# A change to a kernel

A Trainium2 kernel in Tile. Each change is traced through the code before it is run; then its result is given, and at the end why.

## The inputs

From the reference program:

~~~python
D_MODEL = 1024
BATCH = 1
SEQ = 128
DEPTH = 1
DEC_BATCH = 1
DEC_SEQ = 2048
PAST_LEN = 128
GRID_W = 64
W_BR = 512
N_BRANCH = 3
H_A = 4
DK = 128
DV = 128
CONV_K = 3
DELTA_CHUNK = 64
G_B = 4
CH_B = W_BR // G_B
CHUNK_B = 128
G_C = 4
CH_C = W_BR // G_C
N_IN = 3 * W_BR + 4 * H_A + 6 * W_BR + N_BRANCH * D_MODEL
EPS = 1e-6
kernel_name = 'hybrid_delta_sgu_fourier_flow_step'
_drawn_inputs = setup_inputs
def setup_inputs(seed: int = 0) -> dict:
    key = jax.random.key(seed)
    ks = jax.random.split(key, 24)
    nrm = lambda k, s: jax.random.normal(k, s, jnp.float32)
    dt = jnp.exp(jax.random.uniform(ks[8], (DEPTH, 2, H_A), jnp.float32) * (np.log(0.1) - np.log(0.001)) + np.log(0.001))
    return {
        'x_prompt': nrm(ks[0], (BATCH, SEQ, D_MODEL)),
        'x_sample': nrm(ks[1], (DEC_BATCH, DEC_SEQ, D_MODEL)),
        'state_delta': 0.5 * nrm(ks[2], (DEC_BATCH, DEPTH, 2, H_A, DK, DV)),
        'c': nrm(ks[3], (DEC_BATCH, D_MODEL)),
        'c_ctx': nrm(ks[4], (D_MODEL,)),
        'ln_g': 1.0 + 0.05 * nrm(ks[5], (DEPTH, D_MODEL)),
        'w_ada': 0.5 * D_MODEL ** -0.5 * nrm(ks[6], (DEPTH, D_MODEL, 3 * D_MODEL)),
        'b_ada': 0.02 * nrm(ks[7], (DEPTH, 3 * D_MODEL)),
        'w_in': D_MODEL ** -0.5 * nrm(ks[9], (DEPTH, D_MODEL, N_IN)),
        'conv_w': CONV_K ** -0.5 * nrm(ks[10], (DEPTH, CONV_K, 3 * W_BR)),
        'a_log': jnp.log(jax.random.uniform(ks[11], (DEPTH, 2, H_A), jnp.float32, 1.0, 16.0)),
        'dt_bias': dt + jnp.log(-jnp.expm1(-dt)),
        'o_norm_g': 1.0 + 0.05 * nrm(ks[12], (DEPTH, DV)),
        'sgu_norm_g': 1.0 + 0.05 * nrm(ks[13], (DEPTH, W_BR)),
        'w_spatial': CHUNK_B ** -0.5 * nrm(ks[14], (DEPTH, G_B, CHUNK_B, CHUNK_B)),
        'b_spatial': 1.0 + 0.02 * nrm(ks[15], (DEPTH, G_B, CHUNK_B)),
        'w_branch': W_BR ** -0.5 * nrm(ks[16], (DEPTH, N_BRANCH, W_BR, D_MODEL)),
        'w_out': D_MODEL ** -0.5 * nrm(ks[17], (DEPTH, D_MODEL, D_MODEL)),
        'final_g': 1.0 + 0.05 * nrm(ks[18], (D_MODEL,)),
    }
def setup_inputs(seed=0):
    import zlib
    import numpy as np
    out = dict(_drawn_inputs(seed))
    spreads = {}
    factors = {'state_delta': 4.312, 'o_norm_g': 8.0, 'sgu_norm_g': 8.0, 'b_spatial': 8.0}
    for name, (base, spread) in spreads.items():
        noise = np.random.default_rng([zlib.crc32(name.encode()), seed]).standard_normal(out[name].shape)
        drawn = base * np.exp(spread * noise) if base else spread * noise
        out[name] = __import__('jax').numpy.asarray(drawn.astype(out[name].dtype))
    for name, factor in factors.items():
        out[name] = (out[name] * factor).astype(out[name].dtype)
    return out
~~~

## The kernel

This version passes the check below. Parts that the changes do not touch are left out, as marked.

~~~python
import math
from contextlib import ExitStack
import numpy as np
import concourse.bass as bass
import concourse.tile as tile
from concourse import mybir
from concourse._compat import with_exitstack
F32 = mybir.dt.float32
F16 = mybir.dt.float16
I32 = mybir.dt.int32
BF16 = mybir.dt.bfloat16
AF = mybir.ActivationFunctionType
# ... lines 13 to 16 left out
P = 128
# ... lines 18 to 34 left out
QUADS = [(0, 512, 512, 0), (1024, 1536, 512, 512), (2048, 2112, 64, 1024)]
# ... lines 36 to 50 left out
def _const_array():
# ... lines 52 to 71 left out
    for n_, (kind, k) in enumerate(planes):
# ... lines 73 to 86 left out
    def bd(ms):
        m = np.zeros((P, P))
        for n_, x in enumerate(ms):
# ... lines 90 to 96 left out
    c32 = np.ascontiguousarray(np.concatenate([out[n_] for n_, _ in _CONSTS], 1).astype(np.float32))
# ... lines 98 to 132 left out
class _W:
    pass
class _InTurn:
# ... lines 136 to 146 left out
    def queued(self):
        e = self.engine.engine
        newest = next((i for i in reversed(self.tc.nc.cur_bb.bb.instructions) if i.engine == e), None)
        return ExitStack() if newest is None else self.tc.issue_after(newest)
@with_exitstack
def hybrid_flow_kernel(ctx: ExitStack, tc: tile.TileContext, x_prompt, x_sample, state_delta, c, c_ctx, w_ada,
# ... lines 153 to 158 left out
    def nm(s):
        uid[0] += 1
        return f"{s}_{uid[0]}"
    def pool(stack, name, bufs, **kw):
        return stack.enter_context(tc.tile_pool(name=name, bufs=bufs, **kw))
    def sb(pl, shape, tag, dt=F32, bufs=None):
        kw = {} if bufs is None else {"bufs": bufs}
        return pl.tile(list(shape), dt, tag=tag, name=nm(tag), **kw)
    cp = pool(ctx, "cp", 1)
    xnp = pool(ctx, "xnp", 1)
    wp = pool(ctx, "wp", 2)
    drp = pool(ctx, "drp", 1, space=DRAM)
    ps_mm = pool(ctx, "ps_mm", 3, space=PSUM)
# ... lines 172 to 174 left out
    ep = pool(ctx, "ep", 2)
# ... lines 176 to 214 left out
        n_ = t.shape[-1] // 4
# ... lines 216 to 230 left out
        st = sb(wp, [P, nkt, cols], "wst" if cols == P else tag + "st", bufs=2 if cols == P else 1)
# ... lines 232 to 234 left out
    def converting(w, st, nkt, cols=P, hi=None, lo=None, tag="w", bufs=5, nth=0):
# ... lines 236 to 252 left out
        if isx is None:
            w.own = inv
# ... lines 255 to 259 left out
    def convert(st, nkt, *args, **kw):
        w = _W()
        for _ in converting(w, st, nkt, *args, **kw):
            pass
# ... lines 264 to 266 left out
    def gemm_T(ps, w, c0, rh, rl, nkt=KT, start=True, stop=True):
        for k in range(nkt):
# ... lines 269 to 271 left out
            if k % 2:
                pace.part(rh.shape[-1] / 400)
# ... lines 274 to 283 left out
    for i, (n_, g) in enumerate(_blocks()):
        if n_ == C_G:
            break
        wlist.append((w_blk[i], KT, "z" if n_ == C_ZA else "v" if n_ == C_V else "w", 4))
        if n_ >= C_G:
            n_ = (n_ - C_G) // D
            wlist.append((w_brb[n_, g], 4, "b", 2, n_ * KT + g))
# ... lines 291 to 293 left out
    def read_next(p_=None):
        if p_ is not None:
            st = sb(p_, [P, D], "ab", bufs=7).rearrange("p (k c) -> p k c", k=KT)
            load(st, wlist[len(wread)][0].rearrange("p (k c) -> p k c", k=KT))
            wread.append(st)
        elif len(wread) < min(len(wdone) - len(wsteps) + 2, len(wlist)):
            src, nkt, tag, bufs = wlist[len(wread)][0:4]
            wread.append(read_w(src, nkt))
    def begin():
# ... lines 303 to 307 left out
        wdone.append(_W())
        wsteps.append(converting(wdone[i], wread[i], wlist[i][1], tag=wlist[i][2], bufs=wlist[i][3], nth=(wlist[i] + (0,))[4]))
        return True
    def weight_step():
# ... lines 312 to 315 left out
        if wsteps or begin():
            if next(wsteps[0], 1):
                wsteps.pop(0)
                wlate[0] = 2
    def fetch(upto):
        goal[0] = max(goal[0], min(upto, len(wlist)))
# ... lines 322 to 332 left out
    class Pace:
        def __init__(self):
            self.gen, self.acc, self.quota, self.fine, self.given = None, 0.0, 1.0, False, 0.0
        def start(self, gen, quota):
            self.gen, self.acc, self.quota = gen, 0.0, quota
# ... lines 338 to 345 left out
        def steps(self, us):
            self.acc += us
            while self.gen is not None and self.acc >= self.quota:
                self.acc -= self.quota
                if next(self.gen, 0) == 0:
                    self.gen = None
        def drain(self):
            while self.gen is not None:
                if next(self.gen, 0) == 0:
                    self.gen = None
    pace = Pace()
# ... lines 357 to 364 left out
    convw = lambda j, ct: pc[:, 8 + j * 12 + ct:8 + j * 12 + ct + 1]
# ... lines 366 to 374 left out
    def ada_sum(acc, st, ks, fresh=True):
        for i, k in enumerate(ks):
# ... lines 377 to 385 left out
    def row_blocks(t0, tn):
        xs = []
        for j in range(tn // P):
            xs.append(sb(p0p, [P, D], "ab", bufs=7))
# ... lines 390 to 399 left out
        n_ = xss.shape[-1]
# ... lines 401 to 404 left out
        n_ = rs.shape[-1]
# ... lines 406 to 454 left out
        out, n_ = (ms, 4) if i else (sh, 6)
# ... lines 456 to 468 left out
    p_ = block_pair(0)
# ... lines 470 to 472 left out
    adr = row_copy(p_)
# ... lines 474 to 479 left out
    p_ = block_pair(2)
# ... lines 481 to 485 left out
    adr = row_copy(p_)
# ... lines 487 to 492 left out
    p_ = block_pair(4)
    fetch(2)
    while begin():
        pass
    step0, step1 = [lambda w_=w_: next(w_, 0) for w_ in wsteps[:2]]
    step0()
    adr = row_copy(p_)
# ... lines 500 to 507 left out
    p_ = block_pair(8)
# ... lines 509 to 511 left out
    adr = row_copy(p_)
# ... lines 513 to 515 left out
    p_ = block_pair(10)
# ... lines 517 to 520 left out
    adr = row_copy(p_)
# ... lines 522 to 546 left out
    def silu_za(ti, gs, mid=None):
        t0, tn = TBS[ti]
# ... lines 549 to 554 left out
        for i, phase in enumerate(phases):
# ... lines 556 to 562 left out
    def finish(ti, gs, pss):
        t0, tn = TBS[ti]
        for g, ps in zip(gs, pss):
            sg = sb(ep, [P, tn], "sg", bufs=4)
            A.activation(sg, ps, AF.Sigmoid, scale=zaw[g].inv)
            V.scalar_tensor_tensor(sg, ps, zaw[g].inv, sg, ALU.mult, ALU.mult)
            if szlate:
                SY.dma_start(*szlate.pop())
            szlate.append((szD[g, :, t0:t0 + tn], sg))
# ... lines 572 to 578 left out
    for ti, (t0, tn) in enumerate(TBS):
# ... lines 580 to 591 left out
        for k in range(KT):
            x, hi, _ = part_of(k)
# ... lines 594 to 597 left out
            if ti == 0 and k == 1:
                for w in wdone[:2]:
                    V.tensor_mul(w.inv, w.own, isx)
            if k == 3 and late is not None:
                finish(*late)
        if ti == 0:
            fetch(4)
            while begin():
                pass
            two = wsteps[:]
            for w in two:
                next(w)
            zaw.extend(wdone[:4])
            wnext[0] = 4
            for k in range(KT):
                if k == 3:
                    for w in two:
                        next(w)
                if k < 6:
                    low(k)
            def others():
                for w in two:
                    next(w)
                low(6)
                low(7)
                for w in two:
                    next(w, 0)
# ... lines 625 to 664 left out
    SY.dma_start(*szlate.pop())
# ... lines 666 to 684 left out
    v4.extend(sb(v4p, [P, 4, KT, P], n_, F16) for n_ in ("v4hi", "v4lo"))
    a1 = ExitStack()
    a1p = pool(a1, "a1p", 2)
    def decays():
# ... lines 689 to 707 left out
        blob = sb(dq, [P, 2, WB], "tok").rearrange("p d x -> p (d x)")
# ... lines 709 to 712 left out
        dtb = sb(a1p, [P, 2, H], "dtb", bufs=1)
        al = sb(a1p, [P, 2, H], "al", bufs=1)
# ... lines 715 to 748 left out
        V.tensor_scalar(flat(neg), flat(eg), -1.0 / FS, None, ALU.mult)
        yield 1
        gamR = dram("gamR", [2, NCH * H, P])
        for d in range(2):
            pt = bank(ps_d, [HN, P])
            PE.transpose(pt, flat(gam)[:, d * HN:(d + 1) * HN], ident)
            gr = sb(a1p, [HN, P], "gr", bufs=1)
            V.tensor_copy(gr, pt)
            SY.dma_start(gamR[d], gr)
        negs = cst[:, _COFF["neg_f"][0]:_COFF["neg_b"][1]].rearrange("p (d o i) -> p d o i", d=2, o=1).to_broadcast([P, 2, H, P])
        def rows_of(t):
            if t % 5 in (0, 1):
                row = sb(dq, [P, 2, WB], "dc", bufs=2)
            elif t % 5 == 2:
                row = sb(dq, [P, 1024], "E").rearrange("p (d x) -> p d x", d=2)
            else:
                if t % 5 == 3:
                    xb[0] = sb(dq, [P, 2048], "XB")
                row = xb[0][:, (t % 5 - 3) * 1024:(t % 5 - 2) * 1024].rearrange("p (d x) -> p d x", d=2)
            row = row.rearrange("p d (h i) -> p d h i", h=H)
            for d in range(2):
                SY.dma_start(row[:, d], gamR[d, t * H:(t + 1) * H, :].rearrange("h (o i) -> o h i", o=1).to_broadcast([P, H, P]))
            return row
        def flush(t, row):
            A.activation(row, row, AF.Exp)
            A.dma_start(decD[t], row.rearrange("p d h i -> p d (h i)"))
        xb = [None]
        ready = [rows_of(t) for t in range(3)]
        yield 1
        last = None
        for t in range(NCH):
            if t + 3 < NCH:
                ready.append(rows_of(t + 3))
            row = ready[t]
            g4 = gam[:, :, t, :].rearrange("p d (h o) -> p d h o", o=1).to_broadcast([P, 2, H, P])
            V.tensor_tensor(row, row, g4, ALU.subtract)
            V.tensor_tensor(row, row, negs, ALU.min)
            yield 1
            if last is not None:
                flush(*last)
            last = (t, row)
            yield 1
        flush(*last)
        yield 1
    def as_pair(hi, lo, src, s):
        made = A.activation(hi, src, AF.Copy, scale=s)
        V.scalar_tensor_tensor(lo, src, s, hi, ALU.mult, ALU.subtract)
        return made
    x2 = (xh, xl)
    sD = [dram(f"s{p_}", [P, 4, 2, 4, cn], F16) for p_, (_, _, cn, _) in enumerate(QUADS)]
    tD = dram("tw", [4, P, 4, 2 * 4 * P], F16)
# ... lines 800 to 807 stand in the diff
                for on, f, kk, ts in ((G, f21, k, b), (V, f11, k, a), (G, f22, k + 4, b), (G, f12, k + 4, a)):
                    on.tensor_tensor(f, xh[:, kk, ts], xl[:, kk, ts], ALU.add)
                yield 1
                V.tensor_tensor(f22, f21, f22, ALU.add)
                G.tensor_tensor(f21, f11, f21, ALU.subtract)
                yield 1
                V.tensor_tensor(f11, f22, f11, ALU.subtract)
                V.tensor_tensor(f12, f12, f11, ALU.subtract)
                for i, f in enumerate((f22, f11, f21, f12)):
                    st = sb(ep, [P, 2, cn], "st", F16, bufs=3)
                    A.copy(st[:, 0], f)
# ... lines 819 to 828 stand in the diff
            raw = sb(a1p, [P, LP], "raw")
            G.memset(raw[:, 0:1], 0.0)
            G.memset(raw[:, NS + 1:NS + 3], 0.0)
            G.memset(raw[:, LP - 1:LP], 0.0)
            for t0, tn in TBS:
                flip[0] ^= 1
                ps = bank(ps_d if flip[0] else ps_mm, [P, tn])
                gemm_T(ps, w, 0, xh[:, :, t0:t0 + tn], xl[:, :, t0:t0 + tn])
                o = t0 + 1 if t0 < NS else t0 + 3
# ... lines 838 to 847 stand in the diff
            V.scalar_tensor_tensor(y, raw[:, 2:LP], convw(2, ct), y, ALU.mult, ALU.add)
            for c0 in range(0, LP - 2, CQ):
                c1 = min(c0 + CQ, LP - 2)
                A.activation(raw[:, 1 + c0:1 + c1], y[:, c0:c1], AF.Sigmoid)
                G.tensor_tensor(y[:, c0:c1], y[:, c0:c1], raw[:, 1 + c0:1 + c1], ALU.mult)
            G.dma_start(qkvD[ct], y)
            if ct < 4 or ct > 7:
                A.activation(raw[:, 1:LP - 1], y, AF.Square, accum_out=vqs[:, ct:ct + 1])
    wsn = sb(ep, [P, WB], "st", bufs=3).rearrange("p (g q) -> p g q", g=4)
# ... lines 857 to 864 stand in the diff
    kvD = [dram(f"kv{t}", [P, 2, WB]) for t in range(NCH)]
    nD = [[dram(f"n{d}_{t}", [P, 2, WB], F16) for t in range(NCH)] for d in range(2)]
    qkD = [[dram(f"qk{d}_{t}", [P, 2, WB], F16) for t in range(NCH)] for d in range(2)]
    ofD = [dram(f"of{t}", [P, WB]) for t in range(NCH)]
    obD = [dram(f"br{n}", [4, P, NTOK]) for n in range(3)]
    oss = [sb(cp, [P, 20], f"oss{n}") for n in range(3)]
    GROUPS = [[16], list(range(0, 4)), list(range(4, 8)), list(range(8, 12)), list(range(12, 16))]
    ndD = [dram(f"nd{g}", [2, len(ts), H, P, 32]) for g, ts in enumerate(GROUPS)]
    eD = [dram(f"ei{g}", [2, 32, len(ts), H * 512], F16) for g, ts in enumerate(GROUPS)]
    hs = lambda h: slice(h * P, (h + 1) * P)
    def chunk_off(t):
        return t * P if t < 16 else NS + 2
    def bc(col, n):
        return col.rearrange("p (h o) -> p h o", o=1).to_broadcast([P, H, n])
    d2 = pool(dl, "dqc", 1, side="right")
    def rows(part, t):
        x = sb(d2, [P, H, P], "kq" if part else "qr", bufs=3 if part else 2)
        SY.dma_start(x, qkvD[part * 4:part * 4 + 4, :, chunk_off(t):chunk_off(t) + P].rearrange("h p t -> p h t"))
        return x
    owed = []
    def late(pairs=(), made=None):
        while owed and (made is None or len(owed) > 1):
            with tc.issue_after((made or owed[-1][1]).ins):
                for dst, src in owed.pop(0)[0]:
                    A.dma_start(dst, src)
        if made is not None:
            owed.append((list(pairs), made))
            with tc.issue_after(made.ins):
                if extra:
                    A.dma_start(*extra.pop(0))
    extra = []
    def prep(g, ci, t, nxt, held):
        tok = sb(dq, [P, 2, WB], "tok")
        ss = sb(dq, [P, 2, H], "ss2", bufs=2)
        cur = dict(held)
        def turned(part):
            ps = bank(ps_d, [P, WB])
            for h in range(H):
                PE.transpose(ps[:, hs(h)], cur[part][:, h, :], ident)
            return ps
        def norm(ps, i):
            sq = sb(dq, [P, WB], "sq")
            for h in range(H):
                A.activation(sq[:, hs(h)], ps[:, hs(h)], AF.Square, accum_out=ss[:, i, h:h + 1])
            V.tensor_scalar(ss[:, i, :], ss[:, i, :], EPS, None, ALU.add)
            G.tensor_tensor(ss[:, i, :], ss[:, i, :], mhalf.to_broadcast([P, H]), ALU.pow)
        def more(key, make):
            if nxt is not None:
                held[key] = make()
        more(1, lambda: rows(1, nxt))
# ... lines 915 to 923 left out
        qr = cur[0].rearrange("p h x -> p (h x)")
# ... lines 925 to 938 left out
        dc = cur["dc"]
# ... lines 940 to 970 left out
        dc = sb(dq, [P, 2, WB], "dc", bufs=2)
        SY.dma_start(dc, decD[t])
        return dc
    def base_inverse(g):
# ... lines 975 to 978 left out
        E = sb(dq, [P, 1024], "E")
# ... lines 980 to 985 left out
        for _ in range(8):
# ... lines 987 to 1018 left out
    def level(d, t):
# ... lines 1020 to 1024 left out
        b0 = a0 = d
        if len(wide) < 2:
            wide.append([zeroed(2 * H * P, f"R16{k}"), zeroed(2 * H * 64, f"T16{k}"), d])
# ... lines 1028 to 1042 left out
        first, second = slice(64 * a0, 64 * a0 + 64), slice(64 - 64 * a0, 128 - 64 * a0)
        for i in range(3):
# ... lines 1045 to 1047 left out
            src = nD[d][t].rearrange("(a b m) l x -> m a b l x", a=2, b=2)[:, :, b0, i // 2]
            i0 = 32 * (1 - b0)
            for a in range(2):
                SY.dma_start(N3[gi, a, 0:WB - 96], src[:, a, i0 + 64 * a:i0 + 64 * a + WB - 96])
        n_ = sb(dq, [P, 2, WB], "sn", F16, bufs=2)
# ... lines 1053 to 1055 left out
        for h in range(H):
            for a in range(2):
                mm(ps[:, h, a], Nf[:, a * WB + h * P:a * WB + h * P + P], ES[:, h, 2 * a + b0, 0, wT])
# ... lines 1059 to 1062 left out
        for b in range(2):
            G.tensor_copy(T16[rows(a0, b), :, :, b], ES[0:32, :, 2 * a0 + b, :, wT])
# ... lines 1065 to 1070 left out
        for h in range(H):
            c0 = h * 512 + (2 * a0 + 1 - b0) * 128 + wR * 32
            mm(ps2[:, h], Ef[:, c0:c0 + P], Qf[:, h * 64 + a0 * 32:h * 64 + a0 * 32 + 32])
        for h in range(H):
            mm(ps1[:, h], Qf[:, h * 64:h * 64 + P], ES[:, h, 1 - b0::2, 0, wR])
# ... lines 1076 to 1079 left out
        negated(*[T16[rows(a0, 1 - b0), :, l, b0] for l in range(2)], ps2[0:32])
        for a in (1 - a0, a0):
            negated(*[R16[rows(a, b0), :, l, 2 * a + 1 - b0] for l in range(2)], ps1[32 * a:32 * a + 32, :, a, :])
# ... lines 1083 to 1095 left out
        half = slice(2 - 2 * a0, 4 - 2 * a0)
# ... lines 1097 to 1126 left out
    def scan():
        order = [(d, s_, t) for d in range(2) for s_, t in enumerate([16] + (list(range(16)) if d == 0 else list(range(15, -1, -1))))]
# ... lines 1129 to 1143 left out
        R = next(lev)
        for _ in range(14):
            yield 1
        for i in range(3):
            with tc.issue_after(newest[0].ins):
                next(lev)
            if i == 1:
                nlev = level(*order[1][::2])
                R2 = next(nlev)
            for _ in range(3):
                yield 1
        att = iter(())
        for i_, (d, s_, t) in enumerate(order):
# ... lines 1157 to 1173 left out
            next(lev, None)
            yield 1
            next(att, None)
            yield 1
            next(lev, None)
            yield 1
            next(nlev, None)
            yield 1
            next(att, None)
# ... lines 1183 to 1196 left out
            next(nlev, None)
            later = level(*order[i_ + 2][::2]) if i_ < 32 else iter(())
            R3 = next(later, None)
            yield 1
            next(att, None)
# ... lines 1202 to 1213 left out
                    st = sb(dq, [P, WB], "of")
# ... lines 1215 to 1222 left out
            next(nlev, None)
# ... lines 1224 to 1227 left out
            for _ in att:
                pass
# ... lines 1230 to 1232 left out
        for _ in att:
            yield 1
    def finish(t, o):
        of = sb(dq, [P, WB], "of")
# ... lines 1237 to 1250 left out
        A.activation(of, o, AF.Square, accum_out=oss[0][:, t:t + 1])
# ... lines 1252 to 1254 left out
        s0 = sb(dq, [P, 2, WB], "tok")
# ... lines 1256 to 1258 left out
        A.activation(sb(dq, [P, 1024], "E"), s0.rearrange("p d x -> p (d x)"), AF.Square, scale=math.sqrt(8.0), accum_out=vqs[:, 4:5])
# ... lines 1260 to 1271 left out
    def delta():
        nonlocal dq
        seq = [(g, ci, t) for g, ts in enumerate(GROUPS) for ci, t in enumerate(ts)]
        held = {1: rows(1, 16), 2: rows(2, 16), 0: rows(0, 16), "dc": decay_rows(16)}
        yield from bounds()
        base = iter(())
        for i_, (g, ci, t) in enumerate(seq):
# ... lines 1279 to 1283 left out
            for n_, _ in enumerate(prep(g, ci, t, seq[i_ + 1][2] if i_ < 16 else None, held)):
                yield 1
                if next(base, 0):
# ... lines 1287 to 1293 left out
        for _ in base_inverse(4):
# ... lines 1295 to 1301 left out
        pace.quota, pace.fine = SCAN, True
# ... lines 1303 to 1305 left out
    pace.start(delta(), QUOTA)
    def silu_unit(ti, w, out_scale=None):
        t0, tn = TBS[ti]
        ps = bank(ps_mm, [P, tn])
        gemm_T(ps, w, 0, xh[:, :, t0:t0 + tn], xl[:, :, t0:t0 + tn])
        sg = sb(ep, [P, tn], "sg", bufs=4)
        with tc.high_priority():
            A.activation(sg, ps, AF.Sigmoid, scale=w.inv)
        with tc.high_priority():
            V.scalar_tensor_tensor(sg, ps, w.inv if out_scale is None else out_scale, sg, ALU.mult, ALU.mult)
        return sg
    def gate_unit(n, g, ti, w, src, sg=None, out_scale=None):
        t0, tn = TBS[ti]
        own = sg is None
        if own:
            sg = silu_unit(ti, w, out_scale)
        o = sb(ep, [P, tn], "st", bufs=3)
        G.tensor_tensor(o, sg, src, ALU.mult)
        A.activation(sg, o, AF.Square, accum_out=oss[n][:, g * 5 + ti:g * 5 + ti + 1])
        G.dma_start(obD[n][g, :, t0:t0 + tn], o)
        pace.tick(tn / 100 if own else 0.2)
# ... lines 1327 to 1343 left out
    vinv = sb(ep, [P, 4], "vinv", bufs=1)
    for i in range(4):
        V.tensor_copy(vinv[:, i:i + 1], vw[i].inv)
    def spatial(t, vn):
# ... lines 1348 to 1353 left out
        vout.append((t, vs))
    def vstore(made):
        t, vs = vout.pop(0)
# ... lines 1357 to 1359 left out
    for t in range(NCH):
# ... lines 1361 to 1366 left out
        vn = sb(ep, [P, WB], "sg", bufs=4).rearrange("p (i c) -> p i c", i=4)
# ... lines 1368 to 1370 left out
        v2 = sb(ep, [P, WB], "st", bufs=3).bitcast(F16).rearrange("p (l x) -> p l x", l=2)
# ... lines 1372 to 1384 left out
        pace.tick(5.2)
# ... lines 1386 to 1393 left out
    for t0, tn in TBS:
        SY.dma_start(vnext[:, t0:t0 + tn], vsD[0][:, t0:t0 + tn])
    for g in range(4):
# ... lines 1397 to 1401 left out
        for ti, (t0, tn) in enumerate(TBS):
# ... lines 1403 to 1407 left out
            pace.tick(tn / 100)
# ... lines 1409 to 1412 left out
    for n_, (a, b) in _COFF.items():
# ... lines 1414 to 1424 left out
    for g in range(4):
        xw, zw = getw(2, 2)
        for gh in range(1):
# ... lines 1428 to 1445 left out
            for q in range(0, NCH, 4):
                qn = min(4, NCH - q)
                ps = bank(ps_mm, [P, qn, P])
                for i in range(qn):
                    t = q + i
                    gemm_N(ps[:, i, :], xh[:, :, t * P:(t + 1) * P], xl[:, :, t * P:(t + 1) * P], xw, 0, P)
                    pace.part(1.5)
# ... lines 1453 to 1458 left out
                pace.tick(1.5 * qn)
# ... lines 1460 to 1490 left out
            for q4 in range(5):
                if q4 < 3:
                    fronts.append(silu_unit(q4, zw, zs))
                    pace.tick(4.0)
                nx = rows_in(q4) if q4 < 4 else None
                if held is not None:
                    rows_out(q4 - 1, held)
                    pace.tick(2.5)
# ... lines 1499 to 1504 left out
            for ti, (t0, tn) in enumerate(TBS):
# ... lines 1506 to 1512 left out
    bwp.append(pool(mr_, "bwp", 1))
# ... lines 1514 to 1516 left out
    def branch_scale(n, cols):
        ss = sb(ep, [P, 1], "bss2")
        V.tensor_reduce(ss, oss[n][:, 0:cols], AX.X, ALU.add)
        V.tensor_copy(bsums[:, n:n + 1], ss)
        return scales(ss, ep, "bsc")
    def branch_block(n, s, t0, tn):
        def loaded(g):
            st = sb(ep, [P, tn], "st", bufs=3)
            SY.dma_start(st, obD[n][g, :, t0:t0 + tn])
            return st
        sts = [loaded(g) for g in range(3)]
        yield
        for g in range(4):
            if g == 1:
                sts.append(loaded(3))
            st = sts[g]
# ... lines 1533 to 1535 left out
    def merge(n, first, inv, each=None, then=None, step=None):
        steps, sinv = iter(()), None
        for db in range(KT):
            gw, bw = getw(2, 2)
            binv = sb(ep, [P, 2], "binv")
# ... lines 1541 to 1546 left out
            for h0, hn, tbs in HALVES:
# ... lines 1548 to 1550 left out
                for t0, tn in tbs:
                    if first and db == 0:
                        for tb in TBS[0:2] if t0 == 0 else TBS[TBS.index((t0, tn)) + 1:][:1]:
                            for _ in branch_block(n, s1_, *tb):
                                pass
                    ps = bank(ps_mm, [P, tn])
                    gemm_T(ps, gw, 0, xh[:, :, t0:t0 + tn], xl[:, :, t0:t0 + tn])
                    sg = sb(ep, [P, tn], "sg", bufs=4)
                    with tc.high_priority():
                        gated_[0] = A.activation(sg, ps, AF.Sigmoid, scale=gw.inv)
# ... lines 1561 to 1563 left out
                    if first:
                        with tc.high_priority():
                            V.scalar_tensor_tensor(mr, ps, binv[:, 1:2], sg, ALU.mult, ALU.mult)
                    else:
                        with tc.high_priority():
                            V.scalar_tensor_tensor(sg, ps, binv[:, 1:2], sg, ALU.mult, ALU.mult)
                        G.tensor_tensor(mr, mr, sg, ALU.add)
# ... lines 1571 to 1573 left out
                    pace.tick(tn * MT)
                    if sinv is not None:
                        for _ in steps:
                            pass
                        steps = branch_block(then[0], s_, t0, tn)
                        next(steps, 0)
                (SY if first else G).dma_start(mD[db][:, h0:h0 + hn], mrow)
        for _ in steps:
            pass
        return sinv
    gateD = dram("gate", [2, D])
    def gate_rows():
        for blk in range(4):
# ... lines 1587 to 1589 left out
                st = sb(wp, [P, 4, 256], "wst", bufs=2)
                SY.dma_start(st, w_ada_[k0 * P:(k0 + 4) * P, cs].rearrange("(k p) c -> p k c", p=P))
                yield from ada_sum(acc, st, range(k0, k0 + 4), k0 == 0)
            gr = sb(ep, [P, 512], "st", bufs=3)[0:2, 0:256]
            SY.dma_start(gr, b_ada_[None, cs].to_broadcast([2, 256]))
            ps = bank(ps_x, [2, 256])
            for g in range(2):
                mm(ps, sel[:, g, :], acc[:, g, :], g == 0, g == 1)
            V.tensor_add(gr, ps, gr)
            SY.dma_start(gateD[:, blk * 256:(blk + 1) * 256], gr)
    gates = gate_rows()
    def out_w():
        for j in range(4):
            sts = [sb(wop, [P, KT, P], "osts") for _ in range(2)]
            for st, i in zip(sts, (j, j + 4)):
                SY.dma_start(st, w_outb[i].rearrange("p (k c) -> p k c", c=P))
            yield 1
            yield 1
            ss = sb(wop, [P, 2], "oss2")
            for i in range(2):
                with tc.issue_after(gated_[0].ins):
                    A.activation(sb(wop, [P, KT, P], "slot", F16), sts[i], AF.Square, accum_out=ss[:, i:i + 1])
                yield 1
            sb16 = sb(wop, [P, 1], "oss2b", BF16)
            V.tensor_add(sb16, ss[:, 0:1], ss[:, 1:2])
            s, inv = scales(None, wop, "osc", sb16)
            for i in (j, j + 4):
                V.tensor_copy(winv[:, i:i + 1], inv)
            yield 1
            def put(dst, src):
                slot = sb(wop, [P, 2, 4, P], "slot", F16)
                as_pair(slot[:, 0], slot[:, 1], src, s)
                SY.dma_start(dst, slot.rearrange("p l k c -> p l (k c)"))
            for i in range(2):
                for q in range(2):
                    put(woD[j + 4 * i, :, :, q * 512:(q + 1) * 512], sts[i][:, halves[q]])
                    yield 1
            b11, b21, b12, b22 = [st[:, q] for st in sts for q in halves]
            for q, out, x, y in ((0, b11, b12, b11), (2, b12, b22, b12), (1, b22, b22, b11), (3, b21, b21, b22)):
                G.tensor_tensor(out, x, y, ALU.subtract)
                yield 1
                put(tD[q, :, j, :].rearrange("p (l x) -> p l x", l=2), out)
    weights_out = out_w()
    s1_, inv_ = branch_scale(1, 20)
    inv_ = merge(1, True, inv_, then=(2, 20), step=lambda db: next(weights_out, 0) if 0 < db < 6 else 0)
    def finish_delta(db):
        if db == KT - 1:
            pace.drain()
            queued[0] = True
            cs_.close()
            last_.append(pool(last_s, "last", 1, side="right"))
# ... lines 1641 to 1646 stand in the diff
        for j in (1, 2, 3) if i is None else (i,):
            with tc.issue_after(taken.pop()) if taken else ExitStack():
                for q_ in (p_, 2) if p_ else (p_,):
                    cn = QUADS[q_][2]
# ... lines 1651 to 1657 stand in the diff
        if db > 3 and db < KT - 1:
            next(weights_out, 0)
            next(weights_out, 0)
        if 1 < db and early:
            i = early.pop(0)
            st = sb(ep, [P, 512], "st", bufs=3)
            SY.dma_start(st, w_brb[0, i])
            with tc.issue_after(gated_[0].ins):
                A.activation(st, st, AF.Square, accum_out=bsums[:, 3 + i:4 + i])
    gscale = sb(cp, [P, 4 * 4], "gscale")
    ginv = sb(cp, [P, 4], "ginv")
    wgD = dram("wg", [4, 4, 2, P, KT * P], F16)
    wbD = dram("wb", [4, 2, 2, P, 4 * P], F16)
    w_gate = len(_blocks()) - KT
    class pair_weights:
        def __init__(self, i, again):
            self.gen = self.stored(i) if again else self.made(i)
            self.due = next(self.gen)
        def upto(self, u):
            while self.due is not None and self.due <= u:
                self.due = next(self.gen, None)
        def stored(self, i):
            pair = lambda: [sb(wp, [P, KT, P], n_, F16, bufs=4) for n_ in ("whi", "wlo")]
            self.inv = ginv[:, i:i + 1]
            yield 1
            self.branch = [[sb(wq_[0], [P, 4, P], n2, F16, bufs=4) for n2 in ("bhi", "blo")] for _ in range(2)]
            for n_ in range(2):
                for l in range(2):
                    SY.dma_start(self.branch[n_][l], wbD[i, n_, l].rearrange("p (k c) -> p k c", c=P))
            for due, w_, names in ((3, 0, ("b11", "t2")), (5, 1, ("b21", "t3")), (8, 2, ("t1", "t4")), (10, 3, ("b22",))):
                yield due
                ts = pair()
                for l in range(2):
                    SY.dma_start(ts[l][:, 0:4 * len(names)], wgD[i, w_, l][:, 0:512 * len(names)].rearrange("p (k c) -> p k c", c=P))
                for n_, name in enumerate(names):
                    setattr(self, name, [t[:, 4 * n_:4 * n_ + 4] for t in ts])
        def made(self, i):
            yield 1
            js = (i, i + 4)
            sts = [sb(wp, [P, KT, P], "wst", bufs=2) for _ in js]
            for st, j in zip(sts, js):
                SY.dma_start(st, w_blk[w_gate + j].rearrange("p (k c) -> p k c", c=P))
            bst = sb(wq_[0], [P, 2, 4, P], "bst")
            for n_, j in enumerate(js):
                SY.dma_start(bst[:, n_], w_brb[0, j].rearrange("p (k c) -> p k c", c=P))
            t2 = sb(wq_[0], [P, 4, P], "wt2")
            t_ = gscale[:, 4 * i:4 * i + 4]
            self.inv = ginv[:, i:i + 1]
            s = t_[:, 1:2]
            yield 3
            ss = sb(wp, [P, 2], "wss2", bufs=2)
            for n_, st in enumerate(sts):
# ... lines 1710 to 1716 left out
            _, inv = exponents(ps, t_)
# ... lines 1718 to 1728 left out
            b11, b21, b12, b22 = [st[:, q] for st in sts for q in halves]
# ... lines 1730 to 1743 left out
            self.t1 = put(w2, 0, sts[0])
# ... lines 1745 to 1748 left out
            for n_, j in enumerate(js):
                b = [sb(wq_[0], [P, 4, P], n2, F16, bufs=4) for n2 in ("bhi", "blo")]
                as_pair(b[0], b[1], bst[:, n_], bs_[:, j:j + 1])
                self.branch.append(b)
# ... lines 1753 to 1758 left out
            for n_, b in enumerate(self.branch):
# ... lines 1760 to 1762 left out
    for _ in weights_out:
        pass
# ... lines 1765 to 1767 left out
    for p_, (_, b0, cn, _) in enumerate(QUADS):
        for l in range(2):
            SY.dma_start(x2[l][:, 0:4, b0:b0 + cn], sD[p_][:, 0, l])
# ... lines 1771 to 1777 left out
    def quarters(k, t0, m4, mr):
        turn_[0] ^= 1
        T7 = sevens[turn_[0]]
        S = tmp.rearrange("p (a n c) -> p a n c", a=2, n=4)
        x4, x8 = [m.rearrange("p (a s c) -> p a s c", a=2, s=2) for m in (m4, mr)]
        V.tensor_tensor(S[:, :, 0], x4[:, :, 1], x8[:, :, 1], ALU.add)
        G.tensor_tensor(S[:, :, 2], x4[:, :, 0], x4[:, :, 1], ALU.subtract)
        V.tensor_tensor(S[:, :, 1], S[:, :, 0], x4[:, :, 0], ALU.subtract)
        V.tensor_tensor(S[:, :, 3], x8[:, :, 0], S[:, :, 1], ALU.subtract)
        made = as_pair(T7[:, :, 0, 1:3], T7[:, :, 1, 1:3], x8, ms_s)
        with tc.issue_after(made.ins):
            as_pair(T7[:, :, 0, 0], T7[:, :, 1, 0], x4[:, :, 0], ms_s)
        for a in range(2):
            as_pair(T7[:, a, 0, 3:7], T7[:, a, 1, 3:7], S[:, a], ms_s)
        G.dma_start(paD[t0 // 256:t0 // 256 + 2, k].rearrange("a p x -> p a x"), T7.rearrange("p a l n c -> p a (l n c)"))
    turn_ = [0]
    msc = sb(cp, [P, 4], "msc4")
    b16 = sb(cp, [P, 27], "bsums16", BF16)
    V.tensor_copy(b16, bsums)
    ps = bank(ps_x, [P, 27])
    mm(ps, ones16, b16)
    V.tensor_copy(bsums, ps)
    V.tensor_reduce(msc[:, 0:3], bsums[:, 3:27].rearrange("p (n g) -> p n g", n=3), AX.X, ALU.max)
    V.tensor_mul(msc[:, 0:3], msc[:, 0:3], bsums[:, 0:3])
    V.tensor_reduce(msc[:, 3:4], msc[:, 0:3], AX.X, ALU.add)
    V.tensor_scalar(msc[:, 3:4], msc[:, 3:4], 3.0, None, ALU.mult)
    ms_s, ms_i = exponents(msc[:, 3:4], msc)
    def scale_gate(out, src, inv):
        k = inv.shape[-1]
        G.tensor_tensor(out.rearrange("p (k x) -> p k x", k=k), src.rearrange("p (k x) -> p k x", k=k),
                        inv.rearrange("p (k o) -> p k o", o=1).to_broadcast([P, k, P]), ALU.mult)
    gp, last_load = [], []
    bscale = sb(cp, [P, 4 * KT], "bscale")
    bs_, bi_ = exponents(bsums[:, 3:3 + KT], bscale)
    V.tensor_scalar(bi_, bi_, inv_, None, ALU.mult)
    def part(ps, w, r, fresh=True, nk=4):
        for k in range(nk):
            mm(ps, w[0][:, k, :], r[0][:, k, :], fresh and k == 0, False, not fresh)
            mm(ps, w[0][:, k, :], r[1][:, k, :], False, False, not fresh)
            mm(ps, w[1][:, k, :], r[0][:, k, :], False, k == nk - 1, not fresh)
    def total(out, ps, other):
        with tc.high_priority():
            V.tensor_tensor(out, ps, other, ALU.add)
    def sigmoid(out, src, w):
        with tc.high_priority():
            A.activation(out, src, AF.Sigmoid, scale=w.inv)
    def last_merge(i, p_, w, after, ending):
        a0, b0, cn, _ = QUADS[p_]
        a, b = slice(a0, a0 + cn), slice(b0, b0 + cn)
        js = (i, i + 4)
        mr = [sb(orp, [P, 2 * cn], "mr", bufs=4) for _ in js]
        for t, j in zip(mr, js):
            SY.dma_start(t, mD[j][:, a0:a0 + 2 * cn])
        tokens = lambda k, ts: [x[:, k:k + 4, ts] for x in x2]
        small = p_ == 1
        if small:
            c0, d0, cs, _ = QUADS[2]
            c, d = slice(c0, c0 + cs), slice(d0, d0 + cs)
            pm = sb(orp, [P, 2, 2 * cs], "pm")
            for n_, j in enumerate(js):
                SY.dma_start(pm[:, n_], mD[j][:, c0:c0 + 2 * cs])
# ... lines 1839 to 1844 stand in the diff
            part(ps, w_, [sums[sum_, p_][:, l] for l in range(2)] if sum_ else tokens(*ts[0]), fresh)
            if small:
                part(p7[:, n_], w_, [sums[sum_, 2][:, l] for l in range(2)] if sum_ else tokens(*ts[1]))
            step()
        def gated(n_, ts, c_):
            ps = bank(ps_d, [P, cn])
            part(ps, w.branch[n_], [o16[:, l, :, ts] for l in range(2)])
            with tc.high_priority():
                V.scalar_tensor_tensor(c_, ps, bi_[:, js[n_]:js[n_] + 1], c_, ALU.mult, ALU.mult)
            m_ = mr[n_][:, ts.start - a0:ts.stop - a0]
            G.tensor_tensor(m_, m_, c_, ALU.add)
            step()
            return m_
        if not small:
            c = d = None
        R = bank(ps_mm, [P, cn])
        multiply(R, w.b11, ((0, a), (0, c)), True, 0)
        p1 = sb(ep, [P, cn], "sg", bufs=4)
        with tc.high_priority():
            A.copy(p1, R)
        Y = bank(ps_mm, [P, cn])
        multiply(Y, w.t2, None, True, 1, 1)
        u2 = sb(ep, [P, cn], "st", bufs=3)
        total(u2, Y, p1)
        multiply(R, w.b21, ((4, a), (4, c)), False, 2)
        c11 = sb(ep, [P, cn], "sg", bufs=4)
        sigmoid(c11, R, w)
        multiply(Y, w.t3, None, False, 3, 2)
        u3 = sb(ep, [P, cn], "st", bufs=3)
        total(u3, Y, p1)
        X = bank(ps_mm, [P, cn])
        multiply(X, w.t1, ((0, b), (0, d)), True, 4)
        total(u3, X, u3)
        sigmoid(u3, u3, w)
        m1a = gated(0, a, c11)
        multiply(Y, w.t4, ((4, b), (4, d)), False, 5)
        total(p1, Y, p1)
        sigmoid(p1, p1, w)
        m2b = gated(1, b, u3)
        multiply(X, w.b22, None, False, 6, 3)
        total(u2, X, u2)
        sigmoid(u2, u2, w)
        if ending:
            ending()
        m1b = gated(0, b, p1)
        quarters(i, b0, m1b, m2b)
        if small:
            q_ = sb(ep, [P, 7, cs], "sg", bufs=4)
            r_ = sb(ep, [P, 4, cs], "st", bufs=3)
            A.copy(q_.rearrange("p n c -> p (n c)"), p7.rearrange("p n c -> p (n c)"))
            for out, x, y in ((r_[:, 0], 0, 2), (q_[:, 1], 0, 1), (q_[:, 3], 1, 3), (r_[:, 1], 3, 5), (r_[:, 3], 3, 4), (q_[:, 4], 1, 4),
                              (r_[:, 2], 4, 6)):
# ... lines 1897 to 1903 stand in the diff
                part(ps[:, n_], w.branch[n_], [o16[:, l, :, c0:c0 + 2 * cs] for l in range(2)])
            for n_ in range(2):
                g_ = r_[:, 2 * n_:2 * n_ + 2].rearrange("p n c -> p (n c)")
                V.scalar_tensor_tensor(g_, ps[:, n_], bi_[:, js[n_]:js[n_] + 1], g_, ALU.mult, ALU.mult)
                G.tensor_tensor(pm[:, n_], pm[:, n_], g_, ALU.add)
                SY.dma_start(mD[js[n_]][:, c0:c0 + 2 * cs], pm[:, n_])
    whi, wlo = [x[:, :, 1024:2048].rearrange("p i (k c) -> p i k c", c=P) for x in x2]
# ... lines 1911 to 1917 stand in the diff
        t0 = (1024, 0)[i % 3]
        return o16[:, :, :, t0:t0 + 7 * P].rearrange("p l k (n c) -> p k l n c", c=P)
    def in_turn(dst, src):
        with tc.issue_after(last_load[0].ins):
            last_load[0] = SY.dma_start(dst, src)
    firsts = [8, 10, 12, 14, 0, 2, 4, 6]
    ready = []
    def next_pair(load=SY.dma_start):
        i = len(ready)
        if i < len(firsts):
            ready.append(own(i))
            for l in range(2):
                load(ready[i][:, :, l].rearrange("p k n c -> p k (n c)"), paD[firsts[i] // 2, :, :, l * 7 * P:(l + 1) * 7 * P].rearrange("k p x -> p k x"))
    tw = {q: x[:, k0:k0 + 4, 0:1024].rearrange("p j (l k c) -> p j l k c", l=2, k=4) for q, x, k0 in ((1, xh, 0), (2, xh, 4), (0, xl, 0), (3, xl, 4))}
    def sums_of(q):
        in_turn(tw[q].rearrange("p j l k c -> p j (l k c)"), tD[q])
    def gates_in():
        gp.extend(sb(wp, [P, D], "wst", bufs=2)[:, 0:n_] for n_ in (512, D))
        last_load.append(SY.dma_start(gp[0], gateD[1:2, 0:512].to_broadcast([P, 512])))
# ... lines 1937 to 1947 stand in the diff
            if 3 < n_ < 7:
                next(gates, 0)
            if n_ == 7 and u == 0:
                gates_in()
            if n_ == 7 and u in (4, 6):
                for q in ((1, 0), (2, 3))[u == 6]:
                    sums_of(q)
        last_merge(i, p_, cur, after, None)
        if nxt is not None:
            nxt.upto(99)
        cur = nxt
        if n_ == 3:
            for l, w_ in enumerate((x2)):
                SY.dma_start(w_[:, :, 1024:2048], woD[:, :, l, :].rearrange("i p x -> p i x"))
            mt = sb(orp, [P, KT, P], "mr", bufs=4)
            SY.dma_start(mt, mD[:, :, NS:NTOK].rearrange("k p t -> p k t"))
            as_pair(p16[0], p16[1], mt, ms_s)
            V.tensor_scalar(winv, winv, ms_i, None, ALU.mult)
        if n_ == 4:
            next_pair()
# ... lines 1968 to 1973 stand in the diff
    op = pool(ctx, "op", 2)
    room = sb(opa, [P, 8 * D + 512], "room")
    gb, fg = gp[1], sb(op, [P, D], "fg", bufs=1)
    left, right = slice(0, 512), slice(512, D)
    gp_right, x_right = [sb(opa, [P, 512], n_) for n_ in ("gpr", "xr")]
    x_left = room[:, 8 * D:8 * D + 512]
    nth = [0]
    def two_rows(t, load=SY.dma_start):
        nth[0] ^= 1
        xr, hh = [[room[:, (4 * i + 2 * nth[0] + j) * D:(4 * i + 2 * nth[0] + j + 1) * D] for j in range(2)] for i in range(2)]
        for j in range(2):
            load(xr[j], xrows((t + j) * P, P))
        return xr, hh
    def rows_done(t, hh, xr):
        ss2 = sb(op, [P, 1], "hss")
        A.activation(xr, hh, AF.Square, accum_out=ss2)
        rsqrt(ss2, ss2, 1.0 / D, 1)
        V.scalar_tensor_tensor(hh, hh, ss2, fg, ALU.mult, ALU.mult)
        SY.dma_start(y_sample[0, t * P:(t + 1) * P], hh)
    def product(ps, pa, n_, w, fresh):
        hi, lo = [pa[:, :, l, n_] for l in range(2)]
        for k in range(4):
            mm(ps, hi[:, k, :], w(0, k), fresh and k == 0, False, not fresh)
            mm(ps, hi[:, k, :], w(1, k), False, False, not fresh)
            mm(ps, lo[:, k, :], w(0, k), False, k == 3, not fresh)
    def quarter(k0, c0, n_=512):
        return lambda l, k: (whi, wlo)[l][:, c0 // P:(c0 + n_) // P, k0 + k, :]
    def summed(q):
        return lambda l, k: tw[q][:, :, l, k, :]
    odd_pair, summed_ = [0], [None]
    def two_tiles(t, pa, xr, hh, end):
        pl = ps_d if odd_pair[0] else ps_mm
        odd_pair[0] ^= 1
        a, Y, X = [bank(pl, [P, 512]) for _ in range(3)]
        p1 = sb(ep, [P, 512], "sg", bufs=4)
        u2, u3 = [sb(ep, [P, 512], "st", bufs=3) for _ in range(2)]
        def gated(j, cs):
            G.tensor_tensor(hh[j][:, cs], hh[j][:, cs], gb[:, cs], ALU.mult)
            G.tensor_tensor(hh[j][:, cs], hh[j][:, cs], xr[j][:, cs], ALU.add)
        def total(out, ps, other):
            with tc.high_priority():
                V.tensor_tensor(out, ps, other, ALU.add)
        product(a, pa, 0, quarter(0, 0), True)
        with tc.high_priority():
            A.copy(p1, a)
        product(Y, pa, 4, summed(1), True)
        total(u2, Y, p1)
        product(a, pa, 1, quarter(4, 0), False)
        with tc.high_priority():
            V.tensor_tensor(hh[0][:, left], a, gb[:, left], ALU.mult)
# ... lines 2024 to 2096 left out
    def prompt_right():
        cols = slice(0, 384), slice(384, 512)
        end = []
        for cs in cols:
            end.append(bank(ps_mm, [P, cs.stop - cs.start]))
# ... lines 2102 to 2127 left out
    for i, t in enumerate(firsts):
# ... lines 2129 to 2146 left out
def kernel(**inputs):
# ... lines 2148 to 2155 left out
    for name in _INS + ["consts", "consts16"]:
        a = fixed[name] if name in fixed else _np.ascontiguousarray(inputs[name])
        arrays[f"in_{name}_dram"] = a
        args.append(nc.dram_tensor(f"in_{name}_dram", a.shape, _mybir.dt.from_np(a.dtype), kind="ExternalInput").ap())
    for i, (shape, dtype) in enumerate(_OUTS):
        dt = _mybir.dt.from_np(_np.dtype(dtype))
        args.append(nc.dram_tensor(f"out_{i}_dram", shape, dt, kind="ExternalOutput").ap())
# ... lines 2163 to 2166 left out
~~~

## The check

Each version is built for the chip and then run in the instruction-level simulator with its race detector on. The run must end, and the outputs must be finite and agree with the reference within bounds. A version can fail by a data race, a semaphore race, a deadlock, NaN or inf, wrong values, a read of memory that it has not written, or a refusal by the build. The simulator fills memory that was never written with NaN and refuses most reads of bytes that still belong to an earlier tile. Tile gives a tile its slot at its first write; tiles of one tag take their slots in the order in which the code first writes them, while other ready work may be reordered; a deadlock over slots is found when the kernel is built.

## Change 1, to the kernel above

~~~diff
--- before.py
+++ after.py
@@ -800,8 +800,9 @@
     woD = dram("wo", [KT, P, 2, KT * P], F16)
     winv = sb(cp, [P, KT], "winv8")
     halves = slice(0, 4), slice(4, 8)
-    def token_sums():
-        for p_, (a0, b0, cn, _) in enumerate(QUADS):
+    def token_sums(*which):
+        for p_ in which:
+            a0, b0, cn, _ = QUADS[p_]
             a, b = slice(a0, a0 + cn), slice(b0, b0 + cn)
             for k in range(4):
                 f11, f12, f21, f22 = [sb(ep, [P, cn], "sg", bufs=4) for _ in range(4)]
@@ -819,10 +820,9 @@
                     (V if i % 2 else G).tensor_tensor(st[:, 1], f, st[:, 0], ALU.subtract)
                     SY.dma_start(sD[p_][:, i, :, k, :], st)
                     yield 1
-    beside = token_sums()
+    beside, small_sums = token_sums(1, 0), token_sums(2)
     flip = [0]
-    pace.start(decays(), 3.2)
-    halfway = [0]
+    pace.start(decays(), 6.0)
     for ct in range(12):
         w = getw(1, 2 if ct < 6 else min(4, 15 - ct))
         for half in range(1):
@@ -838,10 +838,10 @@
                 with tc.high_priority():
                     A.activation(raw[:, o:o + tn], ps, AF.Copy, scale=w.inv)
                 pace.tick(tn / 100)
-                if tn == 512:
-                    halfway[0] ^= 1
-                    for _ in range(1 + halfway[0]):
-                        next(beside, 0)
+                if ct:
+                    next(beside if tn == 512 else small_sums, 0)
+                    if tn < 512:
+                        next(small_sums if ct > 4 else beside, 0)
             y = sb(a1p, [P, LP - 2], "cy")
             A.activation(y, raw[:, 0:LP - 2], AF.Copy, scale=convw(0, ct))
             V.scalar_tensor_tensor(y, raw[:, 1:LP - 1], convw(1, ct), y, ALU.mult, ALU.add)
@@ -857,8 +857,9 @@
     with tc.issue_after(behind.ins):
         SY.dma_start(wsn, w_spatial[0].rearrange("g p q -> p g q"))
     pace.drain()
-    for _ in beside:
-        pass
+    for sums_left in (beside, small_sums):
+        for _ in sums_left:
+            pass
     a1.close()
     kTD = [dram(f"kT{t}", [P, 2, WB], F16) for t in range(NCH)]
     qTD = [dram(f"qT{t}", [P, 2, WB], F16) for t in range(NCH)]
@@ -1641,6 +1642,7 @@
             wq_.append(pool(last_s, "wq", 1, side="right"))
             sums_in(1)
             cur.append(pair_weights(0, False))
+            cur[0].upto(1)
     last_s, last_, wq_, cur = ExitStack(), [], [], []
     taken, sums = [], {}
     def sums_in(p_, i=None):
@@ -1651,7 +1653,7 @@
                     sums[j, q_] = sb(last_[0], [P, 2, 4, cn], f"ts{j}{cn}", F16)
                     SY.dma_start(sums[j, q_], sD[q_][:, j])
     early = list(range(KT))
-    due_ = [9, 6, 5, 4, 3, 1]
+    due_ = [9, 7, 6, 5, 4, 3]
     def norm_step(db):
         if db == KT - 1:
             cur[0].upto(due_.pop())
@@ -1839,6 +1841,8 @@
             p7 = bank(ps_x, [P, 7, cs])
         unit = [0]
         def step():
+            if unit[0] == 2 and held_back:
+                held_back.pop()()
             after(unit[0])
             unit[0] += 1
         def multiply(ps, w_, ts, fresh, n_, sum_=None):
@@ -1897,7 +1901,7 @@
                 G.tensor_tensor(out, q_[:, x], q_[:, y], ALU.add)
             sigmoid(r_.rearrange("p n c -> p (n c)"), r_.rearrange("p n c -> p (n c)"), w)
         m2a = gated(1, a, u2)
-        quarters(i, a0, m1a, m2a)
+        held_back.append(lambda: quarters(i, a0, m1a, m2a))
         if small:
             ps = bank(ps_x, [P, 2, 2 * cs])
             for n_ in range(2):
@@ -1911,7 +1915,7 @@
     p16 = [x[:, :, NS:NTOK] for x in x2]
     order = [(1, i) for i in range(4)] + [(0, i) for i in range(4)]
     cur = cur[0]
-    cur.upto(99)
+    cur.upto(9)
     def own(i):
         if i % 3 == 2:
             return operands(opa, "pa")
@@ -1937,11 +1941,14 @@
         scale_gate(gp[0], gp[0], winv[:, 0:4])
         SY.dma_start(gp[1], gateD[0:1, :].to_broadcast([P, D]))
         scale_gate(gp[1], gp[1], winv)
+    held_back = []
     for n_, (p_, i) in enumerate(order):
         nxt = pair_weights(order[n_ + 1][1], n_ > 2) if n_ < 7 else None
         def after(u):
             if nxt is not None:
                 nxt.upto(u)
+            if n_ == 0 and u == 3:
+                cur.upto(99)
             if n_ == 3 and u in (1, 3, 8):
                 taken.append(newest[0].ins)
                 sums_in(0, {1: 1, 3: 2, 8: 3}[u])
@@ -1968,6 +1975,8 @@
         if n_ == 6:
             for _ in gates:
                 pass
+        if n_ == 7:
+            held_back.pop()()
     ms_.close()
     last_s.close()
     opa = pool(ctx, "opa", 1)
~~~

### Trace

1. The hunks, in the diff's order.
 - `token_sums(*which)` walks the `QUADS` entries it is given. Its tags are "sg" (`ep`, bufs=4) and "st" (`ep`, bufs=3); it stores to `sD[p_]`.
 - `beside, small_sums = token_sums(1, 0), token_sums(2)`: two generators instead of one. The `decays()` quota goes from 3.2 to 6.0 and `halfway` goes.
 - In the `ct` loop, from ct = 1, `beside` is advanced once per 512-token block. On the short block `small_sums` is advanced, then `beside` (ct ≤ 4) or `small_sums` again (ct > 4).
 - Both generators are drained after `pace.drain()`.
 - `cur[0].upto(1)` is added, `due_` changes, and `cur.upto(99)` becomes `cur.upto(9)` with `cur.upto(99)` at n_ = 0, u = 3.
 - `quarters(i, a0, m1a, m2a)` is put into `held_back` and run at unit 2 of the next `last_merge`, or after the last one. It touches "mr" (bufs=4), `tmp`, `sevens` and `paD`.

2. Segments of one generator, per k.
 - S1 first-writes all four "sg" tiles in `on.tensor_tensor(f, xh[:, kk, ts], xl[:, kk, ts], ALU.add)`, then yields.
 - S2 is `V.tensor_tensor(f22, f21, f22, ALU.add)` and the G subtract, then yields.
 - S3 does the two V subtracts, then first-writes the "st" tile for f22 with `A.copy(st[:, 0], f)`.
 - S4, S5 and S6 each first-write one "st" tile, for f11, f21 and f12.
 That is six segments per k. `beside` has 2 × 4 × 6 = 48 and `small_sums` has 24.

3. Calls. `TBS` covers 2048 + 128 tokens, so it has four 512 blocks and one of 128; `oss[n][:, g * 5 + ti...]` agrees with five. For ct 1 to 4 there are five `beside` and one `small_sums` segments per ct; for ct 5 to 11, four and two. `beside` gets 20 + 28 = 48 and ends exactly. `small_sums` gets 4 + 14 = 18, and the last 6 run in the drain. No k is lost and every `sD[p_][:, i, :, k, :]` is written, so coverage closes.

4. Do the two generators contend for "sg"? Each holds four tiles from S1 until S3 to S6, and the tag has four slots. With the 128 block last, the code order is:
 - ct 1: `beside` k=0 S1, S2, S3, S4; `small_sums` k=0 S1; `beside` k=0 S5.
 - ct 2: `beside` k=0 S6; `beside` k=1 S1, S2, S3; `small_sums` k=0 S2; `beside` k=1 S4.
 - ct 3: `beside` k=1 S5, S6; `beside` k=2 S1, S2; `small_sums` k=0 S3; `beside` k=2 S3.

5. At ct 1, `small_sums` S1 wants four "sg" slots. f22 and f11 of `beside` k=0 are spent after S3 and S4. f21 and f12 go free after S5 and S6, which come later in the code. S5 and S6 need only "st" slots, and no "st" tile of `small_sums` stands before them. That work is ready and may run ahead, so this first overlap does not block.

6. At ct 2, `beside` k=1 S1 wants four "sg" slots. The four tiles of `small_sums` k=0 were first written earlier in the code, so they take all four slots as `beside` k=0 gives them up. Can any be released before `beside` k=1 gets one? Each of the four is read by the `A.copy(st[:, 0], f)` and subtract pair of its own "st" tile: `enumerate((f22, f11, f21, f12))`. So none is released before `small_sums` first-writes its own "st" tile for f22, which is S3, at ct 3.

7. Can that "st" write run early? Tiles of one tag are first written in code order. The "st" tile of `beside` k=1 S3, at ct 2, stands before the "st" tile of `small_sums` S3, at ct 3. It is filled by `A.copy` from f22 of `beside` k=1, which comes from an "sg" tile that has no slot yet. The cycle is:
 - `beside` k=1 "sg" waits for a release by `small_sums` k=0;
 - that release waits for the `small_sums` "st" copy;
 - that copy waits, by tag order, for the `beside` k=1 "st" copy;
 - that one waits for the `beside` k=1 "sg" tile.
 No reordering breaks it, because every edge is a data edge, a slot or the tag order. The size of the third "st" slot does not matter either: order binds before capacity.

8. Does the conclusion hang on where the 128 block stands in `TBS`, whose definition is left out? With it first, ct 1 gives `small_sums` S1, then `beside` S1 up to S5, so the "st" tile of `beside` S3 again precedes that of `small_sums` S3 while `small_sums` holds all four "sg" slots. The same cycle forms. The old code had one generator, whose k ends before the next k begins, so it never held two sets.

9. The remaining places. `held_back`: units run 0 to 10 in a merge, and the append follows unit 10's `gated(1, a, u2)`, so the list holds one item at the next unit 2 and is empty at n_ = 0. The lambda's names belong to that call. The item of n_ = 7 runs under `if n_ == 7`. The order of `quarters` calls (b, a, b, a) is unchanged, so `sevens` alternates as before.

10. "mr": after n_ = 3 the tile `mt` takes a slot, and n_ = 4 takes two more while the tiles of n_ = 3 still await their held `quarters`. `mt` is released after `as_pair(p16[0], p16[1], mt, ms_s)`. The held `quarters` needs neither new tile and may run ahead, so no cycle shows here. `paD[4]` is read by `next_pair()` after n_ = 4, behind the `quarters` of n_ = 3 at its unit 2.

11. Weights: `w.t1` is first named at multiply 4, after `after(3)` has run `cur.upto(99)`. Some of the yields in `made` are left out, so whether b11, t2, b21 and t3 are all made by `upto(9)` stays open. In the code it comes later than the cycle.

12. Weighing: the crossed "sg" and "st" holds of steps 6 and 7 are met first, and on every schedule. The Trainium skill does not bear on it; the stated slot rules decide. Forecast: the build finds a deadlock over slots in the interleaved `token_sums` generators.

Verdict before the run: it deadlocks (chance of passing: 4 in 100).

### Result

The version deadlocked.

~~~text
DeadlockException: Deadlock detected!
Tile sg_282_2102 (needed by I-2104, InstTensorTensor from kernel.py::810) is waiting for a slot of tag 'sg' of pool 'ep' (bufs=4); all of that tag's slots are held by sg_265_2004, sg_266_2005, sg_267_2006, sg_268_2007.
Tile E_823_6095 (needed by I-6309, InstMemset from kernel.py::991) is waiting for a slot of tag 'E' of pool 'dqa' (bufs=1); all of that tag's slots are held by E_614_4692.
Tile dc_646_4894 (needed by I-4895, InstDMACopy from kernel.py::973) is waiting for a slot of tag 'dc' of pool 'dqa' (bufs=2); all of that tag's slots are held by dc_549_4352, dc_602_4645.
Tile wst_626_4775 (needed by I-4776, InstDMACopy from kernel.py::226) is waiting for a slot of tag 'wst' of pool 'wp' (bufs=2); all of that tag's slots are held by wst_494_3874, wst_513_4066.
Tile b_593_4588 (needed by I-4589, InstMatmult from kernel.py::197) is waiting for a slot of tag 'b' of pool 'ps_mm' (bufs=3); all of that tag's slots are held by b_539_4308, b_555_4370, b_578_4483.
Tile qr_615_4697 (needed by I-4698, InstDMACopy from kernel.py::883) is waiting for a slot of tag 'qr' of pool 'dqc' (bufs=2); all of that tag's slots are held by qr_548_4350, qr_573_4459.
Tile b_587_4548 (needed by I-4549, InstMatmult from kernel.py::197) is waiting for a slot of tag 'b' of pool 'ps_d0' (bufs=1); all of that tag's slots are held by b_574_4461.
Tile kq_654_4925 (needed by I-4926, InstDMACopy from kernel.py::883) is waiting for a slot of tag 'kq' of pool 'dqc' (bufs=3); all of that tag's slots are held by kq_586_4546, kq_610_4676, kq_633_4796.
Tile tok_608_4674 (needed by I-4690, InstTensorTensor from kernel.py::918) is waiting for a slot of tag 'tok' of pool 'dqa' (bufs=1); all of that tag's slots are held by tok_568_4442.
If the tiles on a line above must be live at the same time, raise bufs= for their tag or give some of them another tag.
  line 2172, in kernel: with _tile.TileContext(nc, schedule_with_timeline_sim=True) as tc:
~~~

## Why change 1 failed

Another version passed the same check. Against the failing version:

~~~diff
--- before.py
+++ after.py
@@ -805,7 +805,8 @@
             a0, b0, cn, _ = QUADS[p_]
             a, b = slice(a0, a0 + cn), slice(b0, b0 + cn)
             for k in range(4):
-                f11, f12, f21, f22 = [sb(ep, [P, cn], "sg", bufs=4) for _ in range(4)]
+                own, sg, st_ = (ep, "sg", "st") if cn == 512 else (a1p, "sgs", "sts")
+                f11, f12, f21, f22 = [sb(own, [P, cn], sg, bufs=4) for _ in range(4)]
                 for on, f, kk, ts in ((G, f21, k, b), (V, f11, k, a), (G, f22, k + 4, b), (G, f12, k + 4, a)):
                     on.tensor_tensor(f, xh[:, kk, ts], xl[:, kk, ts], ALU.add)
                 yield 1
@@ -815,7 +816,7 @@
                 V.tensor_tensor(f11, f22, f11, ALU.subtract)
                 V.tensor_tensor(f12, f12, f11, ALU.subtract)
                 for i, f in enumerate((f22, f11, f21, f12)):
-                    st = sb(ep, [P, 2, cn], "st", F16, bufs=3)
+                    st = sb(own, [P, 2, cn], st_, F16, bufs=3)
                     A.copy(st[:, 0], f)
                     (V if i % 2 else G).tensor_tensor(st[:, 1], f, st[:, 0], ALU.subtract)
                     SY.dma_start(sD[p_][:, i, :, k, :], st)
~~~

The first message line is the fault: `sg_282_2102` waits while `sg_265_2004` to `sg_268_2007`, four consecutive tiles, hold all four slots. By names and ids these are likely one S1 set of `small_sums`, and `sg_282_2102` the f21 of `beside` k=1. Four tiles made together would be 2100 to 2103, and I-2104 is then the first `on.tensor_tensor`, which writes f21.

Under the change, the short block of ct 1 runs `small_sums` k=0 S1 and then `beside` k=0 S5, and ct 2 runs `beside` k=0 S6 and then `beside` k=1 S1. A slot comes free only when the `small_sums` `A.copy(st[:, 0], f)` and its subtract have run, at ct 3. That "st" tile comes, in code order, after the "st" tile of `beside` k=1 S3, which needs the blocked "sg" tile. The rule is the stated one: tiles of one tag are first written in code order. The other lines of the message are likely consequences.

The repair gives the cn = 64 sums their own tags, "sgs" and "sts" in `a1p`, so neither generator waits for the other's slots or order. It is a cure. The kernel before change 1 had one generator: all six segments of a k ran before the next k began.

On a chip. The build stops while the instructions are being ordered, so no program exists and nothing reaches a chip.

The trace in hindsight. Not one step is false. Steps 4, 6 and 7 decided it: `small_sums` k=0 holds the four "sg" slots, `beside` k=1 waits, and the "st" order closes the ring. The recount agrees: 48 and 24 segments, 20 + 28 = 48 and 4 + 14 = 18 advances, 6 left for the drain, units 0 to 10 in a merge. Steps 4 to 7 rest on the left-out `TBS` order with the 128 block last; step 8 tries it first, with the same cycle. The result settles that doubt in favour of a deadlock. Step 11 left open whether `upto(9)` makes enough weights; the passing version keeps those lines and builds, as it keeps `held_back`, which steps 9 and 10 closed.

To carry over. When one generator is split into two that advance in turn and share pool tags, list each tag's first writes in code order across both, and check that a holder of all the slots can release them without a tile that stands later in another shared tag.
